# Two-layer trunk: gated linear attention followed by multi-head latent attention

A Trainium2 kernel in Tile, and a series of changes to it. Each change is traced through the code, then its result is given.

The kernel runs a gated linear attention layer and then a latent attention layer over 512 rows of width 2048, each with its norms, gates and output projection. Activations and most weights are split into a float32r high part and a remainder, and `mm3` adds three TensorE products into PSUM; weights arrive in chunks through `raw`, `w_hi` and `w_lo`. ScalarE and VectorE empty the accumulators, while large intermediates share named one-buffer slots (`g0` to `g3`, `b0` to `b25`) and short-lived ones rotate through six `tmp` buffers. Waits follow from the tile accesses, and a tile receives its slot at its first write, once an earlier holder's last access is done. `issue_after` adds ScalarE ordering edges around the Sin table switch.

## The inputs

The reference program's inputs, by name, type and shape:

~~~text
x: float32 [1, 512, 2048]
positions: int32 [1, 512]
l0_pre_norm: float32 [2048]
l0_gla_w_in: float32 [2048, 6160]
l0_gla_w_gk2: float32 [16, 1024]
l0_gla_b_gk: float32 [1024]
l0_gla_g_onorm: float32 [512]
l0_gla_w_out: float32 [2048, 2048]
l0_post_norm: float32 [2048]
l1_pre_norm: float32 [2048]
l1_mla_w_in: float32 [2048, 3136]
l1_mla_g_qa: float32 [512]
l1_mla_w_qb: float32 [512, 3072]
l1_mla_g_kva: float32 [512]
l1_mla_w_kvb: float32 [512, 4096]
l1_mla_w_out: float32 [2048, 2048]
l1_post_norm: float32 [2048]
~~~

## The kernel

This version passes the check below.

~~~python
import math
import numpy as np
import concourse.bass as bass
from concourse import mybir
DT = mybir.dt
F32 = DT.float32
FR = DT.float32r
I32 = DT.int32
U8 = DT.uint8
BF16 = DT.bfloat16
AF = mybir.ActivationFunctionType
ALU = mybir.AluOpType
AX = mybir.AxisListType
P = 128
S = 512
D = 2048
ST = S // P
KT = D // P
EPS = 1e-6
GH = 4
GDK = 256
GDV = 512
GCH = 64
NCH = S // GCH
GRANK = 16
TAU = 16.0
MH = 16
NOPE = 128
ROPE = 64
RANK = 512
RK = RANK // P
SCALE = (NOPE + ROPE) ** -0.5
GQ0, GK0, GV0, GG0, GL0 = 0, 1024, 2048, 4096, 6144
MQ0, MKV0, MR0, MG0 = 0, 512, 1024, 1088
R_BGK, R_GON, R_GQA, R_GKV = 0, 8, 12, 16
NROWS = 20
LN_EXP_SET = 6
MAGIC = 1.5 * 2.0 ** 23
def _parts(value, bits):
    out, rest = [], value
    for b in bits:
        e = math.floor(math.log2(abs(rest))) - b + 1
        part = math.floor(rest / 2.0 ** e) * 2.0 ** e
        out.append(part)
        rest -= part
    out.append(float(np.float32(rest)))
    return out
class Trunk:
    def __init__(self, tc, a):
        self.tc, self.nc, self.a = tc, tc.nc, a
    def slot(self, tag, shape, dtype, name):
        return self.sl.tile(shape, dtype, tag=tag, name=name)
    def tmp(self, shape, dtype, name):
        return self.sl.tile(shape, dtype, tag="tmp", name=name, bufs=6)
    def acc(self, name, last=False):
        if last:
            return self.psm.tile([P, 512], F32, tag="mm_x", name=name, bufs=1)
        return self.psm.tile([P, 512], F32, tag="mm", name=name, bufs=3)
    def chunk(self, w, k0, nk, segs):
        return self.chunk_split(self.chunk_load(w, k0, nk, segs))
    def chunk_load(self, w, k0, nk, segs):
        nc = self.nc
        wd = sum(n for _, n in segs)
        raw = self.wp.tile([P, nk, wd], F32, tag="raw", name="w_raw", bufs=3)
        o = 0
        for c0, n in segs:
            nc.sync.dma_start(
                raw[:, :, o:o + n],
                w[k0 * P:(k0 + nk) * P, c0:c0 + n].rearrange("(k p) n -> p k n", p=P))
            o += n
        return raw
    def chunk_split(self, raw):
        nc = self.nc
        hi = self.wp.tile(list(raw.shape), FR, tag="w_hi", name="w_hi", bufs=4)
        lo = self.wp.tile(list(raw.shape), FR, tag="w_lo", name="w_lo", bufs=4)
        nc.scalar.copy(hi, raw)
        nc.vector.tensor_tensor(lo, raw, hi.bitcast(F32), ALU.subtract)
        return hi, lo
    def mm3(self, out, lh, ll, rh, rl, start, stop):
        t = self.nc.tensor
        t.matmul(out, lh, rh, start=start, stop=False)
        t.matmul(out, ll, rh, start=False, stop=False)
        t.matmul(out, lh, rl, start=False, stop=stop)
    def block_t(self, w, segs, hi, lo, nk, evac):
        nt = sum(n for _, n in segs) // P
        ps = [self.acc(f"acc{t}", t == 3) for t in range(nt)]
        for k0 in range(0, nk, 2):
            wh, wl = self.chunk(w, k0, 2, segs)
            for t in range(nt):
                c = slice(t * P, (t + 1) * P)
                for kk in range(2):
                    k = k0 + kk
                    self.mm3(ps[t], wh[:, kk, c], wl[:, kk, c], hi[:, k, :], lo[:, k, :],
                             k == 0, k == nk - 1)
                if k0 + 2 == nk:
                    evac(t, ps[t])
    def part_s(self, s, k0, w, ps, cols, hi, lo, nk):
        r = slice(s * P, (s + 1) * P)
        for kk in range(w[0].shape[1]):
            k = k0 + kk
            self.mm3(ps[s][:, cols], hi[:, k, r], lo[:, k, r], w[0][:, kk, :], w[1][:, kk, :],
                     k == 0, k == nk - 1)
    def block_s(self, w, c0, width, off, ps, hi, lo, nk, evac=None, resident=False):
        step = 1024 // width
        cols = slice(off, off + width)
        ks = range(0, nk, step)
        if resident:
            ws = [self.chunk(w, k0, step, [(c0, width)]) for k0 in ks]
            for s in range(ST):
                for k0, wt in zip(ks, ws):
                    self.part_s(s, k0, wt, ps, cols, hi, lo, nk)
                if evac is not None:
                    evac(s, ps[s])
        else:
            for k0 in ks:
                wt = self.chunk(w, k0, step, [(c0, width)])
                for s in range(ST):
                    self.part_s(s, k0, wt, ps, cols, hi, lo, nk)
                    if evac is not None and k0 + step == nk:
                        evac(s, ps[s])
    def split_from(self, ps, hi, lo):
        self.nc.scalar.copy(hi, ps)
        self.nc.vector.tensor_tensor(lo, ps, hi.bitcast(F32), ALU.subtract)
    def rstd_of(self, ssq, n, name, width=1):
        r = self.st.tile([P, width], F32, tag="rstd", name=name, bufs=6)
        self.nc.scalar.activation(r, ssq, AF.Ln, scale=1.0 / n, bias=self.eps)
        self.last_norm = self.nc.scalar.activation(r, r, AF.Exp, scale=-0.5)
        return r
    def sumsq(self, src, acc_col):
        self.nc.scalar.activation(self.junk[:, :src.shape[-1]], src, AF.Square, accum_out=acc_col)
    def total(self, parts, name):
        t = self.st.tile([P, 1], F32, tag="ssq", name=name, bufs=4)
        self.nc.vector.tensor_reduce(t, parts, axis=AX.X, op=ALU.add)
        return t
    def build(self):
        tc, a = self.tc, self.a
        from contextlib import ExitStack
        with ExitStack() as ctx:
            pool = lambda name, **k: ctx.enter_context(tc.tile_pool(name=name, **k))
            self.cp = pool("const", bufs=1)
            self.st = pool("stat", bufs=1)
            self.wp = pool("w", bufs=1)
            self.sl = pool("slots", bufs=1)
            self.dr = pool("dr", bufs=1, space=bass.MemoryType.DRAM)
            self.psm = pool("ps_mm", bufs=4, space=bass.MemoryType.PSUM)
            self.pss = pool("ps_sc", bufs=2, space=bass.MemoryType.PSUM)
            self.pst = pool("ps_t", bufs=2, space=bass.MemoryType.PSUM)
            self.act_hi = self.sl.tile([P, KT, S], FR, tag="act_hi", name="act_hi")
            self.act_lo = self.sl.tile([P, KT, S], FR, tag="act_lo", name="act_lo")
            self.x1d = self.dr.tile([S, D], F32, name="x1d")
            self.ln_exp_set()
            self.start()
            self.gla()
            ssq = self.out_proj(a["l0_gla_w_out"], a["l0_post_norm"],
                                lambda k: (self.act_hi[:, k, :], self.act_lo[:, k, :]),
                                self.between)
            self.mla()
            self.out_proj(a["l1_mla_w_out"], a["l1_post_norm"],
                          lambda k: (self.yh[k], self.yl[k]), self.finish)
    def ln_exp_set(self):
        nc = self.nc
        return nc.scalar.add_instruction(mybir.InstLoadActFuncSet(
            name=nc.get_next_instruction_name(), act_func_set_id=LN_EXP_SET, ins=[], outs=[]))
    def start(self):
        nc, a, cp = self.nc, self.a, self.cp
        xs = a["x"][0]
        xt = [self.slot(f"g{s}", [P, D], F32, f"x{s}") for s in range(ST)]
        rows4 = self.tmp([ST, 512], F32, "gain_rows")
        sel = self.tmp([ST, 4 * P], F32, "row_select")
        cf = cp.tile([P, P + 1], F32, name="cf")
        for g in range(4):
            c = slice(g * 512, (g + 1) * 512)
            nc.sync.dma_start(xt[0][:, c], xs[0:P, c])
            if g == 0:
                nc.scalar.dma_start(rows4, a["l0_pre_norm"].rearrange("(r c) -> r c", c=512))
                nc.scalar.dma_start(sel, a["select"])
                nc.scalar.dma_start(cf, a["consts"])
        self.ident, self.invf = cf[:, 0:P], cf[:, P:P + 1]
        self.eps = cp.tile([P, 1], F32, name="eps")
        nc.vector.memset(self.eps, EPS)
        self.junk = cp.tile([P, 512], BF16, name="junk")
        gpre = [self.slot(f"b{16 + i}", [P, 512], F32, f"gpre{i}") for i in range(4)]
        for g in range(4):
            pt = self.pss.tile([P, 512], F32, tag="sc", name="gain_b")
            nc.tensor.matmul(pt, sel[:, g * P:(g + 1) * P], rows4, start=True, stop=True)
            nc.scalar.copy(gpre[g], pt)
        w = a["l0_gla_w_in"]
        load = lambda i: self.chunk_load(w, 4 * i, 4, [(GV0, 256)])
        raws = [load(0)]
        nc.sync.dma_start(xt[1], xs[P:2 * P, :])
        raws += [load(1), load(2)]
        nc.sync.dma_start(xt[2], xs[2 * P:3 * P, :])
        ws = []
        self.v_ps = [self.acc(f"v_acc{s}", s == 3) for s in range(ST)]
        for s in range(ST):
            parts = self.st.tile([P, 4], F32, tag="parts", name="parts", bufs=2)
            for g in range(4):
                self.sumsq(xt[s][:, g * 512:(g + 1) * 512], parts[:, g:g + 1])
            rstd = self.rstd_of(self.total(parts, "x_ssq"), D, "x_rstd")
            self.rows_to_act(s, xt[s], rstd, gpre)
            for i in range(4):
                if s == 0:
                    if i == 3:
                        raws.append(load(3))
                        nc.sync.dma_start(xt[3], xs[3 * P:4 * P, :])
                    ws.append(self.chunk_split(raws[i]))
                self.part_s(s, 4 * i, ws[i], self.v_ps, slice(0, 256), self.act_hi, self.act_lo, KT)
    def constants(self):
        nc, a, cp = self.nc, self.a, self.cp
        q = nc.gpsimd
        posi = self.tmp([P, P], I32, "posi")
        for b in range(ST):
            q.dma_start(posi[b * 32:(b + 1) * 32, :],
                        a["positions"][0:1, b * P:(b + 1) * P].to_broadcast([32, P]))
        cm = cp.tile([P, 2 * P], U8, name="cm")
        mi = self.tmp([P, 2 * P], I32, "masks")
        q.dma_start(mi, a["masks"])
        nc.vector.tensor_copy(cm, mi)
        self.m_past, self.m_future = cm[:, 0:P], cm[:, P:2 * P]
        rows = self.tmp([P, P], F32, "rows")
        for r0, name in ((R_BGK, "l0_gla_b_gk"), (R_GON, "l0_gla_g_onorm"),
                         (R_GQA, "l1_mla_g_qa"), (R_GKV, "l1_mla_g_kva")):
            n = a[name].shape[0] // P
            q.dma_start(rows[r0:r0 + n, :], a[name].rearrange("(r c) -> r c", c=P))
        self.ones = cp.tile([P, P], F32, name="ones")
        nc.gpsimd.memset(self.ones, 1.0)
        big = cp.tile([P, 1], F32, name="big")
        nc.gpsimd.memset(big, -3.0e38)
        self.big = big.to_broadcast([P, P])
        pt = self.pst.tile([P, 512], F32, tag="pt", name="gcols")
        nc.tensor.transpose(pt[:, 0:NROWS], rows[0:NROWS, :], self.ident[0:NROWS, 0:NROWS])
        self.gcol = cp.tile([P, NROWS], F32, name="gcol")
        nc.vector.tensor_copy(self.gcol, pt[:, 0:NROWS])
        with self.tc.issue_after(self.last_norm.ins):
            self.trig(posi, self.invf)
    def trig(self, posi, invf):
        nc, v = self.nc, self.nc.vector
        ang = self.tmp([P, P], F32, "ang")
        k = self.tmp([P, P], F32, "k")
        v.tensor_copy(ang, posi)
        v.tensor_scalar(ang, ang, invf, None, ALU.mult)
        for mult, bits in ((4096.0, (7, 7, 7, 7)), (1.0, (11, 11))):
            v.tensor_scalar(k, ang, 1.0 / (2.0 * math.pi * mult), MAGIC, ALU.mult, ALU.add)
            v.tensor_scalar(k, k, MAGIC, None, ALU.subtract)
            for part in _parts(2.0 * math.pi * mult, bits):
                v.scalar_tensor_tensor(ang, k, -part, ang, ALU.mult, ALU.add)
        lim = float(np.nextafter(np.float32(math.pi), np.float32(0)))
        both = self.tmp([P, 2 * P], F32, "sin_cos")
        sn, cs = both[:, 0:P], both[:, P:2 * P]
        v.tensor_scalar(sn, ang, lim, -lim, ALU.min, ALU.max)
        v.scalar_tensor_tensor(cs, sn, -1.0, sn, ALU.mult, ALU.max)
        v.tensor_scalar(cs, cs, -1.0, math.pi / 2, ALU.mult, ALU.add)
        last = nc.scalar.activation(both, both, AF.Sin)
        with self.tc.issue_after(last.ins):
            self.ln_exp = self.ln_exp_set()
        nsn = self.tmp([P, P], F32, "nsn")
        v.tensor_scalar(nsn, sn, -1.0, None, ALU.mult)
        self.trigd = self.dr.tile([3, ST, 32, P], F32, name="trigd")
        for i, t in enumerate((cs, nsn, sn)):
            nc.gpsimd.dma_start(self.trigd[i].rearrange("b f n -> (b f) n"), t)
    def rows_to_act(self, s, xrow, rstd, gains):
        nc = self.nc
        cols = slice(s * P, (s + 1) * P)
        for g in range(4):
            xn = self.tmp([P, 512], F32, "xn")
            nc.vector.scalar_tensor_tensor(xn, xrow[:, g * 512:(g + 1) * 512], rstd, gains[g],
                                           ALU.mult, ALU.mult)
            pt = self.pst.tile([P, 512], F32, tag="pt", name="xn_t")
            for j in range(4):
                nc.tensor.transpose(pt[:, j * P:(j + 1) * P], xn[:, j * P:(j + 1) * P], self.ident)
            self.split_from(pt.rearrange("p (k n) -> p k n", n=P),
                            self.act_hi[:, 4 * g:4 * g + 4, cols],
                            self.act_lo[:, 4 * g:4 * g + 4, cols])
    def gla(self):
        nc, a = self.nc, self.a
        w = a["l0_gla_w_in"]
        hi, lo = self.act_hi, self.act_lo
        self.vh, self.vl, self.sg = None, None, [None] * GH
        self.constants()
        self.v_begin()
        self.block_s(w, GV0 + 256, 256, 256, self.v_ps, hi, lo, KT, evac=self.v_evac)
        self.gk_low()
        with self.tc.issue_after(self.ln_exp.ins):
            self.decays(0)
        for h in range(GH):
            if h:
                self.gate_block(h)
            self.qk_block(h)
            if h:
                ps = [self.acc(f"v_acc{s}", s == 3) for s in range(ST)]
                self.v_begin()
                self.block_s(w, GV0 + h * GDV, 512, 0, ps, hi, lo, KT, evac=self.v_evac)
            else:
                self.gate_block(h)
            self.scores(h)
            if h + 1 < GH:
                self.decays(h + 1)
            self.values(h)
        for h in range(GH):
            for vt in range(4):
                k = h * 4 + vt
                nc.scalar.copy(hi[:, k, :], self.sg[h][:, vt, :])
                nc.vector.tensor_tensor(lo[:, k, :], self.sg[h][:, vt, :],
                                        hi[:, k, :].bitcast(F32), ALU.subtract)
    def v_begin(self):
        self.vh = [self.slot(f"b{s}", [P, GDV], FR, f"v_hi{s}") for s in range(ST)]
        self.vl = [self.slot(f"b{4 + s}", [P, GDV], FR, f"v_lo{s}") for s in range(ST)]
    def v_evac(self, s, ps):
        self.split_from(ps, self.vh[s], self.vl[s])
    def gk_low(self):
        nc, v, a = self.nc, self.nc.vector, self.a
        raw = self.tmp([P, KT, GRANK], F32, "gkl_raw")
        nc.gpsimd.dma_start(raw, a["l0_gla_w_in"][:, GL0:GL0 + GRANK].rearrange("(k p) n -> p k n", p=P))
        wl = self.slot("g1", [P, KT, 3 * GRANK], FR, "gkl_w")
        nc.gpsimd.memset(wl[:, :, GRANK:2 * GRANK].bitcast(F32), 0.0)
        nc.scalar.copy(wl[:, :, 0:GRANK], raw)
        v.tensor_tensor(wl[:, :, 2 * GRANK:], raw, wl[:, :, 0:GRANK].bitcast(F32), ALU.subtract)
        m = 3 * GRANK
        ps = self.acc("gkl_acc")
        for k in range(KT):
            nc.tensor.matmul(ps[0:m, :], wl[:, k, :], self.act_hi[:, k, :], start=k == 0, stop=False)
            nc.tensor.matmul(ps[0:m, :], wl[:, k, :], self.act_lo[:, k, :], start=False, stop=k == KT - 1)
        A, B, C = slice(0, GRANK), slice(32, 32 + GRANK), slice(64, 64 + GRANK)
        w2 = self.slot("b24", [96, 512], F32, "w2a"), self.slot("b20", [96, 512], F32, "w2b")
        both = self.slot("g3", [96, 1024 + S], FR, "gk2_r")
        self.w2, self.g2 = both[:, 0:1024], both[:, 1024:]
        for i, t in enumerate(w2):
            c = slice(i * 512, (i + 1) * 512)
            nc.gpsimd.memset(t, 0.0)
            for r in (A, B, C):
                nc.gpsimd.dma_start(t[r, :], a["l0_gla_w_gk2"][:, c])
            nc.scalar.copy(self.w2[:, c], t)
            v.tensor_tensor(self.w2[B, c], t[B, :], self.w2[B, c].bitcast(F32), ALU.subtract)
        g = self.tmp([GRANK, S], F32, "gkl")
        nc.scalar.copy(g, ps[B, :])
        v.tensor_tensor(g, ps[A, :], g, ALU.add)
        nc.gpsimd.memset(self.g2.bitcast(F32), 0.0)
        nc.scalar.copy(self.g2[A, :], g)
        nc.scalar.copy(self.g2[B, :], g)
        v.tensor_tensor(self.g2[C, :], g, self.g2[A, :].bitcast(F32), ALU.subtract)
        self.restart = self.slot("b25", [P, S], F32, "restart")
        nc.gpsimd.memset(self.restart, 1.0)
        nc.gpsimd.memset(self.restart.rearrange("p (j t) -> p j t", t=P)[:, :, 0:1], 0.0)
    def decays(self, h):
        nc, v = self.nc, self.nc.vector
        tl = lambda t: t.rearrange("p (j t) -> p j t", t=P)
        names = ("eqm", "ekm", "eqs", "eke")
        self.e = [[self.slot(f"b{14 + 2 * i + d}", [P, S], F32, f"{n}{d}") for d in range(2)]
                  for i, n in enumerate(names)]
        eqm, ekm, eqs, eke = self.e
        tot = self.st.tile([P, 2, 3], F32, tag="tot", name="tot", bufs=1)
        for d in range(2):
            j = h * 2 + d
            bias = self.gcol[:, R_BGK + j:R_BGK + j + 1]
            z = self.pss.tile([P, 512], F32, tag="sc", name="z")
            nc.tensor.matmul(z, self.w2[:, j * P:(j + 1) * P], self.g2, start=True, stop=True)
            t = self.tmp([P, S], F32, "soft")
            nc.scalar.activation(t, z, AF.Abs, bias=bias)
            nc.scalar.activation(t, t, AF.Exp, scale=-1.0)
            nc.scalar.activation(t, t, AF.Ln, bias=1.0)
            b = self.tmp([P, S], F32, "b")
            v.tensor_scalar(b, z, bias, 0.0, ALU.add, ALU.min)
            v.tensor_tensor(t, b, t, ALU.subtract)
            v.tensor_tensor_scan(b, self.restart, t, 0.0, ALU.mult, ALU.add)
            nc.scalar.activation(eqs[d], b, AF.Exp, scale=1.0 / TAU)
            v.tensor_tensor(tl(t), tl(b), tl(b)[:, :, GCH - 1:GCH].to_broadcast([P, ST, P]), ALU.subtract)
            nc.scalar.activation(eqm[d], t, AF.Exp, scale=1.0 / TAU)
            nc.scalar.activation(ekm[d], t, AF.Exp, scale=-1.0 / TAU)
            u = self.tmp([P, S], F32, "to_end")
            v.tensor_tensor(tl(u), tl(b)[:, :, P - 1:P].to_broadcast([P, ST, P]), tl(b), ALU.subtract)
            nc.scalar.activation(eke[d], u, AF.Exp, scale=1.0 / TAU)
            ends = tl(b)[:, 1:3, P - 1]
            v.tensor_copy(tot[:, d, 0::2], ends)
            v.tensor_tensor(tot[:, d, 1:2], tot[:, d, 0:1], tot[:, d, 2:3], ALU.add)
        self.between_tiles = self.st.tile([P, 2, 3], F32, tag="btw", name="btw", bufs=1)
        nc.scalar.activation(self.between_tiles, tot, AF.Exp, scale=1.0 / TAU)
    def qk_block(self, h):
        v = self.nc.vector
        eqm, ekm, eqs, eke = self.e
        def evac(t, ps):
            d = t % 2
            if t < 2:
                v.scalar_tensor_tensor(eqm[d], ps, GDK ** -0.5, eqm[d], ALU.mult, ALU.mult)
                v.scalar_tensor_tensor(eqs[d], ps, GDK ** -0.5, eqs[d], ALU.mult, ALU.mult)
            else:
                v.tensor_tensor(ekm[d], ps, ekm[d], ALU.mult)
                v.tensor_tensor(eke[d], ps, eke[d], ALU.mult)
        self.block_t(self.a["l0_gla_w_in"], [(GQ0 + h * GDK, GDK), (GK0 + h * GDK, GDK)],
                     self.act_hi, self.act_lo, KT, evac)
    def silu(self, out, ps):
        nc = self.nc
        g = self.tmp([P, 512], F32, "gate")
        nc.vector.tensor_scalar(g, ps, -85.0, None, ALU.max)
        nc.scalar.activation(out, g, AF.Exp, scale=-1.0)
        nc.scalar.activation(out, out, AF.Ln, bias=1.0)
        nc.scalar.activation(out, out, AF.Exp, scale=-1.0)
        nc.vector.tensor_tensor(out, out, g, ALU.mult)
    def gate_block(self, h):
        self.sg[h] = self.slot(f"g{h}", [P, 4, S], F32, f"sg{h}")
        self.block_t(self.a["l0_gla_w_in"], [(GG0 + h * GDV, GDV)], self.act_hi, self.act_lo, KT,
                     lambda t, ps: self.silu(self.sg[h][:, t, :], ps))
    def scores(self, h):
        nc, v, te = self.nc, self.nc.vector, self.nc.tensor
        qm, km, qs, ke = self.e
        qf = [self.slot(f"b{22 + d}", [P, 384], F32, f"qf{d}") for d in range(2)]
        for d in range(2):
            for i, c in enumerate((2, 3, 3)):
                v.tensor_scalar(qf[d][:, i * P:(i + 1) * P], qs[d][:, c * P:(c + 1) * P],
                                self.between_tiles[:, d, i:i + 1], None, ALU.mult)
        self.at_h = [self.slot(f"b{8 + i}", [P, n], FR, f"at_h{i}") for i, n in enumerate((512, 384, 384))]
        self.at_l = [self.slot(f"b{11 + i}", [P, n], FR, f"at_l{i}") for i, n in enumerate((512, 384, 384))]
        at = lambda t, j: (t[0], t[1], t[2][:, 0:256], t[2][:, 256:384])[j]
        pa = self.pss.tile([P, 512], F32, tag="sc", name="a_diag")
        for j in range(ST):
            c = slice(j * P, (j + 1) * P)
            for d in range(2):
                te.matmul(pa[:, c], km[d][:, c], qm[d][:, c], start=d == 0, stop=d == 1)
        dg = self.tmp([P, ST, P], F32, "a_dg")
        nc.gpsimd.memset(dg, 0.0)
        v.copy_predicated(dg, self.m_past[:, None, :].to_broadcast([P, ST, P]),
                          pa.rearrange("p (j c) -> p j c", c=P))
        for j in range(ST):
            hi, lo = at(self.at_h, j)[:, 0:P], at(self.at_l, j)[:, 0:P]
            nc.scalar.copy(hi, dg[:, j, :])
            v.tensor_tensor(lo, dg[:, j, :], hi.bitcast(F32), ALU.subtract)
        p0 = self.pss.tile([P, 512], F32, tag="sc", name="a_off0")
        p1 = self.pss.tile([P, 512], F32, tag="sc", name="a_off1")
        for ps, j, q, o, n in ((p0, 0, lambda d: qs[d][:, P:2 * P], 0, P),
                               (p0, 0, lambda d: qf[d][:, 0:2 * P], P, 2 * P),
                               (p1, 1, lambda d: qs[d][:, 2 * P:3 * P], 0, P),
                               (p1, 1, lambda d: qf[d][:, 2 * P:3 * P], P, P),
                               (p1, 2, lambda d: qs[d][:, 3 * P:4 * P], 2 * P, P)):
            for d in range(2):
                te.matmul(ps[:, o:o + n], ke[d][:, j * P:(j + 1) * P], q(d), start=d == 0, stop=d == 1)
        self.split_from(p0[:, 0:384], self.at_h[0][:, P:512], self.at_l[0][:, P:512])
        self.split_from(p1[:, 0:256], self.at_h[1][:, P:384], self.at_l[1][:, P:384])
        self.split_from(p1[:, 256:384], self.at_h[2][:, P:256], self.at_l[2][:, P:256])
    def values(self, h):
        nc, v, te = self.nc, self.nc.vector, self.nc.tensor
        at = lambda t, j: (t[0], t[1], t[2][:, 0:256], t[2][:, 256:384])[j]
        sg = self.sg[h]
        ssq = self.tmp([P, S], F32, "o_ssq")
        for vt in range(4):
            c = slice(vt * P, (vt + 1) * P)
            po = self.pst.tile([P, 512], F32, tag="pt", name="o_t")
            for j in range(ST):
                self.mm3(po[:, j * P:], self.vh[j][:, c], self.vl[j][:, c], at(self.at_h, j),
                         at(self.at_l, j), j == 0, j == ST - 1)
            if vt == 0:
                nc.scalar.activation(ssq, po, AF.Square)
            else:
                sq = self.tmp([P, S], F32, "o_sq")
                nc.scalar.activation(sq, po, AF.Square)
                v.tensor_tensor(ssq, ssq, sq, ALU.add)
            v.tensor_tensor(sg[:, vt, :], po, sg[:, vt, :], ALU.mult)
        pn = self.pst.tile([P, 512], F32, tag="pt", name="o_norm")
        te.matmul(pn, self.ones, ssq, start=True, stop=True)
        r = self.tmp([P, S], F32, "o_rstd")
        nc.scalar.activation(r, pn, AF.Ln, scale=1.0 / GDV, bias=self.eps)
        nc.scalar.activation(r, r, AF.Exp, scale=-0.5)
        for vt in range(4):
            g = self.gcol[:, R_GON + vt:R_GON + vt + 1]
            v.scalar_tensor_tensor(sg[:, vt, :], sg[:, vt, :], g, r, ALU.mult, ALU.mult)
    def out_proj(self, w, gpost, y_of, then):
        nc, v = self.nc, self.nc.vector
        class Part:
            def __init__(s_, i): s_.i = i
            def __getitem__(s_, key):
                p, k, r = key
                return y_of(k)[s_.i][:, r]
        hi, lo = Part(0), Part(1)
        gp = [self.gain_slots(f"b{16 + i}") for i in range(4)]
        for i in range(4):
            nc.gpsimd.dma_start(gp[i], gpost[None, i * 512:(i + 1) * 512].to_broadcast([P, 512]))
        self.yo = [None] * ST
        parts = [self.st.tile([P, 5], F32, tag=f"yparts{s}", name=f"yparts{s}") for s in range(ST)]
        def evac(i, c0, n, off):
            def f(s, ps):
                if self.yo[s] is None:
                    self.yo[s] = self.slot(f"g{s}", [P, D], F32, f"yo{s}")
                self.sumsq(ps[:, off:off + n], parts[s][:, i:i + 1])
                b = c0 // 512
                v.tensor_tensor(self.yo[s][:, c0:c0 + n], ps[:, off:off + n],
                                gp[b][:, c0 - b * 512:c0 - b * 512 + n], ALU.mult)
                if i == 4:
                    then(s, self.yo[s], self.rstd_of(self.total(parts[s], "y_ssq"), D, "y_rstd"))
            return f
        for i in range(3):
            ps = [self.acc(f"yo_acc{s}", s == 3) for s in range(ST)]
            self.block_s(w, i * 512, 512, 0, ps, hi, lo, KT, evac=evac(i, i * 512, 512, 0))
        ps = [self.acc(f"yo_acc{s}", s == 3) for s in range(ST)]
        self.block_s(w, 1536, 256, 0, ps, hi, lo, KT, evac=evac(3, 1536, 256, 0))
        self.block_s(w, 1792, 256, 256, ps, hi, lo, KT, evac=evac(4, 1792, 256, 256), resident=True)
    def gain_slots(self, tag):
        return self.slot(tag, [P, 512], F32, "gain")
    def between(self, s, yo, rstd):
        nc, v, a = self.nc, self.nc.vector, self.a
        if s == 0:
            self.gpre = [self.slot(f"b{20 + i}", [P, 512], F32, f"gpre{i}") for i in range(4)]
            for i in range(4):
                nc.gpsimd.dma_start(self.gpre[i],
                                    a["l1_pre_norm"][None, i * 512:(i + 1) * 512].to_broadcast([P, 512]))
        r = slice(s * P, (s + 1) * P)
        parts = self.st.tile([P, 4], F32, tag="parts", name="parts", bufs=2)
        for g in range(4):
            c = slice(g * 512, (g + 1) * 512)
            xo = self.slot(f"b{(s * 4 + g) % 8}", [P, 512], F32, "xo")
            nc.gpsimd.dma_start(xo, a["x"][0, r, c])
            v.scalar_tensor_tensor(yo[:, c], yo[:, c], rstd, xo, ALU.mult, ALU.add)
            self.sumsq(yo[:, c], parts[:, g:g + 1])
        nc.sync.dma_start(self.x1d[r, :], yo)
        r1 = self.rstd_of(self.total(parts, "x1_ssq"), D, "x1_rstd")
        self.rows_to_act(s, yo, r1, self.gpre)
    def finish(self, s, yo, rstd):
        nc, v, a = self.nc, self.nc.vector, self.a
        r = slice(s * P, (s + 1) * P)
        for g in range(4):
            c = slice(g * 512, (g + 1) * 512)
            xo = self.tmp([P, 512], F32, "xo")
            nc.gpsimd.dma_start(xo, self.x1d[r, c])
            v.scalar_tensor_tensor(yo[:, c], yo[:, c], rstd, xo, ALU.mult, ALU.add)
            nc.sync.dma_start(a["out"][0, r, c], yo[:, c])
    def mla(self):
        nc, a = self.nc, self.a
        w = a["l1_mla_w_in"]
        hi, lo = self.act_hi, self.act_lo
        cq = self.latent_begin(0, "cq")
        ps = [self.acc(f"cq_acc{s}", s == 3) for s in range(ST)]
        self.block_s(w, MQ0, 256, 0, ps, hi, lo, KT, resident=True)
        self.block_s(w, MQ0 + 256, 256, 256, ps, hi, lo, KT, evac=self.latent_evac)
        self.latent_end(cq, R_GQA)
        ckv = self.latent_begin(8, "ckv")
        ps = [self.acc(f"ckv_acc{s}", s == 3) for s in range(ST)]
        self.block_s(w, MKV0, 512, 0, ps, hi, lo, KT, evac=self.latent_evac)
        self.latent_end(ckv, R_GKV)
        self.cq, self.ckv = cq, ckv
        self.key_rope()
        self.gates = []
        for g in range(4):
            t = self.slot(f"g{g}", [P, 4, S], F32, f"msg{g}")
            self.gates.append(t)
            self.block_t(w, [(MG0 + g * 512, 512)], hi, lo, KT,
                         lambda i, ps, t=t: self.silu(t[:, i, :], ps))
        self.yh, self.yl = [None] * MH, [None] * MH
        self.project(0)
        for p in range(MH // 2):
            self.attend(p)
            if p + 1 < MH // 2:
                self.project(p + 1)
        for h in range(MH):
            if h < 1:
                th, tl = self.slot("b24", [P, S], FR, "y_hi"), self.slot("b25", [P, S], FR, "y_lo")
            elif h < 9:
                th = self.slot(f"b{2 * h - 2}", [P, S], FR, "y_hi")
                tl = self.slot(f"b{2 * h - 1}", [P, S], FR, "y_lo")
            elif h < 10:
                th, tl = self.slot("b22", [P, S], FR, "y_hi"), self.slot("b23", [P, S], FR, "y_lo")
            else:
                th, tl = hi[:, h - 10, :], lo[:, h - 10, :]
            y = self.gates[h // 4][:, h % 4, :]
            nc.scalar.copy(th, y)
            nc.vector.tensor_tensor(tl, y, th.bitcast(F32), ALU.subtract)
            self.yh[h], self.yl[h] = th, tl
    def latent_begin(self, b0, name):
        self.lat_rows = []
        return ([self.slot(f"b{b0 + k}", [P, S], FR, f"{name}_hi{k}") for k in range(RK)],
                [self.slot(f"b{b0 + 4 + k}", [P, S], FR, f"{name}_lo{k}") for k in range(RK)])
    def latent_evac(self, s, ps):
        ssq = self.st.tile([P, 1], F32, tag="ssq", name="lat_ssq", bufs=4)
        self.sumsq(ps, ssq)
        r = self.rstd_of(ssq, RANK, "lat_rstd")
        t = self.tmp([P, RANK], F32, "lat_row")
        self.nc.vector.tensor_scalar(t, ps, r, None, ALU.mult)
        self.lat_rows.append(t)
    def latent_end(self, dst, row):
        nc = self.nc
        for k in range(RK):
            pt = self.pst.tile([P, 512], F32, tag="pt", name="lat_t")
            for s in range(ST):
                nc.tensor.transpose(pt[:, s * P:(s + 1) * P], self.lat_rows[s][:, k * P:(k + 1) * P],
                                    self.ident)
            g = self.gcol[:, row + k:row + k + 1]
            nc.scalar.activation(dst[0][k], pt, AF.Copy, scale=g)
            nc.vector.scalar_tensor_tensor(dst[1][k], pt, g, dst[0][k].bitcast(F32), ALU.mult,
                                           ALU.subtract)
    def key_rope(self):
        nc, v, a = self.nc, self.nc.vector, self.a
        self.cos = self.slot("b22", [P, S], F32, "cos")
        self.sin = self.slot("b23", [P, S], F32, "sin")
        for i in range(4):
            r = slice(32 * i, 32 * i + 32)
            nc.gpsimd.dma_start(self.cos[r, :].rearrange("f (b n) -> f b n", n=P),
                                self.trigd[0].rearrange("b f n -> f b n"))
            nc.gpsimd.dma_start(self.sin[r, :].rearrange("f (b n) -> f b n", n=P),
                                self.trigd[1 + i % 2].rearrange("b f n -> f b n"))
        ps = self.acc("kr_acc")
        for c in range(2):
            raw = self.wp.tile([P, 8, ROPE], F32, tag="raw", name="kr_raw", bufs=3)
            nc.sync.dma_start(raw, a["l1_mla_w_in"][c * 8 * P:(c + 1) * 8 * P, MR0:MR0 + ROPE]
                              .rearrange("(k p) n -> p k n", p=P))
            wt = self.wp.tile([P, 8, 2 * ROPE], FR, tag="w_hi", name="kr_w", bufs=4)
            nc.scalar.copy(wt[:, :, 0:ROPE], raw)
            v.tensor_tensor(wt[:, :, ROPE:], raw, wt[:, :, 0:ROPE].bitcast(F32), ALU.subtract)
            for kk in range(8):
                k = c * 8 + kk
                nc.tensor.matmul(ps, wt[:, kk, :], self.act_hi[:, k, :], start=k == 0, stop=False)
                nc.tensor.matmul(ps, wt[:, kk, :], self.act_lo[:, k, :], start=False, stop=k == KT - 1)
        H = slice(0, ROPE)
        t = self.tmp([P, S], F32, "kr_t")
        nc.scalar.copy(t[H], ps[ROPE:P, :])
        v.tensor_tensor(t[H], ps[H, :], t[H], ALU.add)
        sw = self.tmp([P, S], F32, "kr_sw")
        nc.scalar.copy(sw[0:32], t[32:64])
        nc.scalar.copy(sw[32:64], t[0:32])
        v.tensor_tensor(t[H], t[H], self.cos[H], ALU.mult)
        v.tensor_tensor(sw[H], sw[H], self.sin[H], ALU.mult)
        v.tensor_tensor(t[H], t[H], sw[H], ALU.add)
        self.kr_done = t
    def key_rope_split(self):
        nc, v, t = self.nc, self.nc.vector, self.kr_done
        kh, kl = self.act_hi[:, 14, :], self.act_lo[:, 14, :]
        H, L = slice(0, ROPE), slice(ROPE, P)
        nc.scalar.copy(kh[H], t[H])
        v.tensor_tensor(kl[H], t[H], kh[H].bitcast(F32), ALU.subtract)
        nc.scalar.copy(kh[L], kh[H].bitcast(F32))
        nc.scalar.copy(kl[L], kl[H].bitcast(F32))
        self.krh, self.krl = kh, kl
    def pair_chunk(self, w, c0, hd, cut, k0):
        nc = self.nc
        raw = self.wp.tile([P, 2, 2 * hd], F32, tag="raw", name="pw_raw", bufs=3)
        for h in range(2):
            src = w[k0 * P:(k0 + 2) * P, c0 + h * hd:c0 + (h + 1) * hd].rearrange("(k p) n -> p k n", p=P)
            nc.sync.dma_start(raw[:, :, h * cut:(h + 1) * cut], src[:, :, 0:cut])
            o = 2 * cut + h * (hd - cut)
            nc.sync.dma_start(raw[:, :, o:o + hd - cut], src[:, :, cut:])
        hi = self.wp.tile([P, 2, 2 * hd], FR, tag="w_hi", name="pw_hi", bufs=4)
        lo = self.wp.tile([P, 2, 2 * hd], FR, tag="w_lo", name="pw_lo", bufs=4)
        nc.scalar.copy(hi, raw)
        nc.vector.tensor_tensor(lo, raw, hi.bitcast(F32), ALU.subtract)
        return hi, lo
    def project(self, p):
        nc, v, a = self.nc, self.nc.vector, self.a
        par = p % 2
        if p == 0:
            self.key_rope_split()
            self.pairs = {}
        ah, al = self.act_hi, self.act_lo
        b = par * 6
        qn = [(ah[:, b + i, :], al[:, b + i, :]) for i in range(2)]
        kn = [(ah[:, b + 2 + i, :], al[:, b + 2 + i, :]) for i in range(2)]
        vv = [(ah[:, b + 4 + s // 2, (s % 2) * 256:(s % 2) * 256 + 256],
               al[:, b + 4 + s // 2, (s % 2) * 256:(s % 2) * 256 + 256]) for s in range(ST)]
        qr = [ah[:, 12 + par, :], al[:, 12 + par, :]]
        self.pairs[p] = (qn, kn, vv, qr)
        ps = [self.acc(f"q_acc{i}") for i in range(3)]
        ch = [self.pair_chunk(a["l1_mla_w_qb"], p * 2 * (NOPE + ROPE), NOPE + ROPE, NOPE, k0)
              for k0 in (0, 2)]
        for i in (2, 0, 1):
            c = slice(i * P, (i + 1) * P)
            for k in range(RK):
                wh, wl = ch[k // 2]
                self.mm3(ps[i], wh[:, k % 2, c], wl[:, k % 2, c], self.cq[0][k], self.cq[1][k],
                         k == 0, k == RK - 1)
            if i < 2:
                self.split_from(ps[i], *qn[i])
            else:
                sw = self.tmp([P, S], F32, "qr_sw")
                for g in range(4):
                    nc.scalar.copy(sw[32 * g:32 * g + 32], ps[i][32 * (g ^ 1):32 * (g ^ 1) + 32, :])
                t = self.tmp([P, S], F32, "qr_t")
                v.tensor_tensor(t, ps[i], self.cos, ALU.mult)
                v.tensor_tensor(sw, sw, self.sin, ALU.mult)
                v.tensor_tensor(t, t, sw, ALU.add)
                A, B = slice(0, ROPE), slice(ROPE, P)
                nc.scalar.copy(qr[0][A], t[A])
                v.tensor_tensor(qr[0][B], t[A], qr[0][A].bitcast(F32), ALU.subtract)
                nc.scalar.copy(qr[1][B], t[B])
                v.tensor_tensor(qr[1][A], t[B], qr[1][B].bitcast(F32), ALU.subtract)
        ch = [self.pair_chunk(a["l1_mla_w_kvb"], p * 4 * NOPE, 2 * NOPE, NOPE, k0) for k0 in (0, 2)]
        for i in range(2):
            pk = self.acc(f"k_acc{i}")
            c = slice(i * P, (i + 1) * P)
            for k in range(RK):
                wh, wl = ch[k // 2]
                self.mm3(pk, wh[:, k % 2, c], wl[:, k % 2, c], self.ckv[0][k], self.ckv[1][k],
                         k == 0, k == RK - 1)
            self.split_from(pk, *kn[i])
        for s2 in range(2):
            pv = self.acc(f"v_acc{s2}")
            for i in range(2):
                r = slice((s2 * 2 + i) * P, (s2 * 2 + i + 1) * P)
                for k in range(RK):
                    wh, wl = ch[k // 2]
                    self.mm3(pv[:, i * 256:(i + 1) * 256], self.ckv[0][k][:, r], self.ckv[1][k][:, r],
                             wh[:, k % 2, 256:512], wl[:, k % 2, 256:512], k == 0, k == RK - 1)
            self.split_from(pv, ah[:, b + 4 + s2, :], al[:, b + 4 + s2, :])
    def attend(self, p):
        nc, v, te = self.nc, self.nc.vector, self.nc.tensor
        qn, kn, vv, qr = self.pairs[p]
        for hh in range(2):
            h = 2 * p + hh
            probs = []
            for i in range(ST):
                n = (i + 1) * P
                r = slice(i * P, n)
                if (4 * hh + i) % 3 == 2:
                    sc = self.acc("sc_x", True)
                else:
                    sc = self.pss.tile([P, 512], F32, tag="sc", name="sc")
                self.mm3(sc[:, 0:n], qn[hh][0][:, r], qn[hh][1][:, r], kn[hh][0][:, 0:n],
                         kn[hh][1][:, 0:n], True, False)
                te.matmul(sc[:, 0:n], qr[hh][:, r], self.krh[:, 0:n], start=False, stop=False)
                te.matmul(sc[:, 0:n], qr[hh][:, r], self.krl[:, 0:n], start=False, stop=True)
                v.copy_predicated(sc[:, r], self.m_future, self.big)
                m = self.st.tile([P, 1], F32, tag="mx", name="mx", bufs=4)
                v.tensor_reduce(m, sc[:, 0:n], axis=AX.X, op=ALU.max)
                nm = self.st.tile([P, 1], F32, tag="nmx", name="nmx", bufs=4)
                v.tensor_scalar(nm, m, -SCALE, None, ALU.mult)
                pr = self.tmp([P, S], F32, "pr")
                sm = self.st.tile([P, 1], F32, tag="sm", name="sm", bufs=4)
                nc.scalar.activation(pr[:, 0:n], sc[:, 0:n], AF.Exp, scale=SCALE, bias=nm, accum_out=sm)
                rs = self.st.tile([P, 1], F32, tag="rs", name="rs", bufs=4)
                v.reciprocal(rs, sm)
                nc.scalar.activation(pr[:, 0:n], pr[:, 0:n], AF.Copy, scale=rs)
                probs.append(pr)
            th = [self.slot(f"b{16 + i}", [P, n], FR, f"pt_h{i}") for i, n in enumerate((512, 384, 384))]
            tl = [self.slot(f"b{19 + i}", [P, n], FR, f"pt_l{i}") for i, n in enumerate((512, 384, 384))]
            for g, js in enumerate(((0,), (1,), (2, 3))):
                pt = self.pst.tile([P, 512], F32, tag="pt", name="pt")
                o = 0
                for j in js:
                    for i in range(j, ST):
                        te.transpose(pt[:, o:o + P], probs[i][:, j * P:(j + 1) * P], self.ident)
                        o += P
                self.split_from(pt[:, 0:o], th[g], tl[g])
            at = lambda t, j: (t[0], t[1], t[2][:, 0:256], t[2][:, 256:384])[j]
            po = self.pst.tile([P, 512], F32, tag="pt", name="o_t")
            for j in range(ST):
                c = slice(hh * P, (hh + 1) * P)
                self.mm3(po[:, j * P:], vv[j][0][:, c], vv[j][1][:, c], at(th, j), at(tl, j),
                         j == 0, j == ST - 1)
            y = self.gates[h // 4][:, h % 4, :]
            v.tensor_tensor(y, po, y, ALU.mult)
_INS = ["x", "positions", "l0_pre_norm", "l0_gla_w_in", "l0_gla_w_gk2", "l0_gla_b_gk",
        "l0_gla_g_onorm", "l0_gla_w_out", "l0_post_norm", "l1_pre_norm", "l1_mla_w_in",
        "l1_mla_g_qa", "l1_mla_w_qb", "l1_mla_g_kva", "l1_mla_w_kvb", "l1_mla_w_out", "l1_post_norm"]
def _constants():
    cf = np.zeros((P, P + 1), np.float32)
    cf[:, 0:P] = np.eye(P, dtype=np.float32)
    inv = 10000.0 ** (-np.arange(0, ROPE, 2, dtype=np.float64) / ROPE)
    cf[:, P] = np.tile(inv.astype(np.float32), 4)
    i, j = np.arange(P)[:, None], np.arange(P)[None, :]
    masks = np.zeros((P, 2 * P), np.int32)
    masks[:, 0:P] = i <= j
    masks[:, P:] = j > i
    return {"consts": cf, "masks": masks,
            "select": np.repeat(np.eye(ST, dtype=np.float32), P, axis=1)}
def kernel(**inputs):
    import concourse.bacc as bacc
    import concourse.tile as tile
    from concourse.bass_utils import run_bass_kernel_spmd
    nc = bacc.Bacc("TRN2", target_bir_lowering=False, num_devices=1)
    given = {n: np.ascontiguousarray(inputs[n]) for n in _INS}
    given.update(_constants())
    arrays, a = {}, {}
    for n, x in given.items():
        arrays[f"in_{n}_dram"] = x
        a[n] = nc.dram_tensor(f"in_{n}_dram", x.shape, DT.from_np(x.dtype), kind="ExternalInput").ap()
    a["out"] = nc.dram_tensor("out_0_dram", (1, S, D), F32, kind="ExternalOutput").ap()
    with tile.TileContext(nc, schedule_with_timeline_sim=True) as tc:
        Trunk(tc, a).build()
    r = run_bass_kernel_spmd(nc, [arrays], core_ids=[0])
    return r.results[0]["out_0_dram"]
~~~

## The check

Each version is built for the chip and then run in the instruction-level simulator with its race detector on. The run must end, and the outputs must be finite and agree with the reference within bounds. A version can fail by a data race (a PSUM bank conflict among them), a semaphore race, a deadlock, NaN or inf, wrong values, a read of memory that it has not written, or a refusal by the build. The simulator fills memory that was never written with NaN and refuses most reads of bytes that still belong to an earlier tile. Tile gives a tile its slot at its first write; tiles of one tag take their slots in the order in which the code first writes them, while other ready work may be reordered; a deadlock over slots is found when the kernel is built.

## Change 1, to the kernel above

~~~diff
--- before.py
+++ after.py
@@ -52,10 +52,8 @@
         return self.sl.tile(shape, dtype, tag=tag, name=name)
     def tmp(self, shape, dtype, name):
         return self.sl.tile(shape, dtype, tag="tmp", name=name, bufs=6)
-    def acc(self, name, last=False):
-        if last:
-            return self.psm.tile([P, 512], F32, tag="mm_x", name=name, bufs=1)
-        return self.psm.tile([P, 512], F32, tag="mm", name=name, bufs=3)
+    def acc(self, name):
+        return self.psm.tile([P, 512], F32, tag="mm", name=name)
     def chunk(self, w, k0, nk, segs):
         return self.chunk_split(self.chunk_load(w, k0, nk, segs))
     def chunk_load(self, w, k0, nk, segs):
@@ -83,7 +81,7 @@
         t.matmul(out, lh, rl, start=False, stop=stop)
     def block_t(self, w, segs, hi, lo, nk, evac):
         nt = sum(n for _, n in segs) // P
-        ps = [self.acc(f"acc{t}", t == 3) for t in range(nt)]
+        ps = [self.acc(f"acc{t}") for t in range(nt)]
         for k0 in range(0, nk, 2):
             wh, wl = self.chunk(w, k0, 2, segs)
             for t in range(nt):
@@ -191,7 +189,7 @@
         raws += [load(1), load(2)]
         nc.sync.dma_start(xt[2], xs[2 * P:3 * P, :])
         ws = []
-        self.v_ps = [self.acc(f"v_acc{s}", s == 3) for s in range(ST)]
+        self.v_ps = [self.acc(f"v_acc{s}") for s in range(ST)]
         for s in range(ST):
             parts = self.st.tile([P, 4], F32, tag="parts", name="parts", bufs=2)
             for g in range(4):
@@ -245,12 +243,13 @@
             for part in _parts(2.0 * math.pi * mult, bits):
                 v.scalar_tensor_tensor(ang, k, -part, ang, ALU.mult, ALU.add)
         lim = float(np.nextafter(np.float32(math.pi), np.float32(0)))
-        both = self.tmp([P, 2 * P], F32, "sin_cos")
-        sn, cs = both[:, 0:P], both[:, P:2 * P]
+        sn = self.tmp([P, P], F32, "sn")
         v.tensor_scalar(sn, ang, lim, -lim, ALU.min, ALU.max)
+        cs = self.tmp([P, P], F32, "cs")
         v.scalar_tensor_tensor(cs, sn, -1.0, sn, ALU.mult, ALU.max)
         v.tensor_scalar(cs, cs, -1.0, math.pi / 2, ALU.mult, ALU.add)
-        last = nc.scalar.activation(both, both, AF.Sin)
+        nc.scalar.activation(cs, cs, AF.Sin)
+        last = nc.scalar.activation(sn, sn, AF.Sin)
         with self.tc.issue_after(last.ins):
             self.ln_exp = self.ln_exp_set()
         nsn = self.tmp([P, P], F32, "nsn")
@@ -287,7 +286,7 @@
                 self.gate_block(h)
             self.qk_block(h)
             if h:
-                ps = [self.acc(f"v_acc{s}", s == 3) for s in range(ST)]
+                ps = [self.acc(f"v_acc{s}") for s in range(ST)]
                 self.v_begin()
                 self.block_s(w, GV0 + h * GDV, 512, 0, ps, hi, lo, KT, evac=self.v_evac)
             else:
@@ -486,9 +485,9 @@
                     then(s, self.yo[s], self.rstd_of(self.total(parts[s], "y_ssq"), D, "y_rstd"))
             return f
         for i in range(3):
-            ps = [self.acc(f"yo_acc{s}", s == 3) for s in range(ST)]
+            ps = [self.acc(f"yo_acc{s}") for s in range(ST)]
             self.block_s(w, i * 512, 512, 0, ps, hi, lo, KT, evac=evac(i, i * 512, 512, 0))
-        ps = [self.acc(f"yo_acc{s}", s == 3) for s in range(ST)]
+        ps = [self.acc(f"yo_acc{s}") for s in range(ST)]
         self.block_s(w, 1536, 256, 0, ps, hi, lo, KT, evac=evac(3, 1536, 256, 0))
         self.block_s(w, 1792, 256, 256, ps, hi, lo, KT, evac=evac(4, 1792, 256, 256), resident=True)
     def gain_slots(self, tag):
@@ -525,12 +524,12 @@
         w = a["l1_mla_w_in"]
         hi, lo = self.act_hi, self.act_lo
         cq = self.latent_begin(0, "cq")
-        ps = [self.acc(f"cq_acc{s}", s == 3) for s in range(ST)]
+        ps = [self.acc(f"cq_acc{s}") for s in range(ST)]
         self.block_s(w, MQ0, 256, 0, ps, hi, lo, KT, resident=True)
         self.block_s(w, MQ0 + 256, 256, 256, ps, hi, lo, KT, evac=self.latent_evac)
         self.latent_end(cq, R_GQA)
         ckv = self.latent_begin(8, "ckv")
-        ps = [self.acc(f"ckv_acc{s}", s == 3) for s in range(ST)]
+        ps = [self.acc(f"ckv_acc{s}") for s in range(ST)]
         self.block_s(w, MKV0, 512, 0, ps, hi, lo, KT, evac=self.latent_evac)
         self.latent_end(ckv, R_GKV)
         self.cq, self.ckv = cq, ckv
@@ -703,10 +702,7 @@
             for i in range(ST):
                 n = (i + 1) * P
                 r = slice(i * P, n)
-                if (4 * hh + i) % 3 == 2:
-                    sc = self.acc("sc_x", True)
-                else:
-                    sc = self.pss.tile([P, 512], F32, tag="sc", name="sc")
+                sc = self.pss.tile([P, 512], F32, tag="sc", name="sc")
                 self.mm3(sc[:, 0:n], qn[hh][0][:, r], qn[hh][1][:, r], kn[hh][0][:, 0:n],
                          kn[hh][1][:, 0:n], True, False)
                 te.matmul(sc[:, 0:n], qr[hh][:, r], self.krh[:, 0:n], start=False, stop=False)
@@ -721,7 +717,7 @@
                 nc.scalar.activation(pr[:, 0:n], sc[:, 0:n], AF.Exp, scale=SCALE, bias=nm, accum_out=sm)
                 rs = self.st.tile([P, 1], F32, tag="rs", name="rs", bufs=4)
                 v.reciprocal(rs, sm)
-                nc.scalar.activation(pr[:, 0:n], pr[:, 0:n], AF.Copy, scale=rs)
+                v.tensor_scalar(pr[:, 0:n], pr[:, 0:n], rs, None, ALU.mult)
                 probs.append(pr)
             th = [self.slot(f"b{16 + i}", [P, n], FR, f"pt_h{i}") for i, n in enumerate((512, 384, 384))]
             tl = [self.slot(f"b{19 + i}", [P, n], FR, f"pt_l{i}") for i, n in enumerate((512, 384, 384))]
@@ -767,7 +763,7 @@
         arrays[f"in_{n}_dram"] = x
         a[n] = nc.dram_tensor(f"in_{n}_dram", x.shape, DT.from_np(x.dtype), kind="ExternalInput").ap()
     a["out"] = nc.dram_tensor("out_0_dram", (1, S, D), F32, kind="ExternalOutput").ap()
-    with tile.TileContext(nc, schedule_with_timeline_sim=True) as tc:
+    with tile.TileContext(nc) as tc:
         Trunk(tc, a).build()
     r = run_bass_kernel_spmd(nc, [arrays], core_ids=[0])
     return r.results[0]["out_0_dram"]
~~~

This change takes every `acc` tile from one four-buffer `mm` tag, keeps all `sc` tiles in `pss`, splits `sin_cos` into `sn` and `cs`, moves the `pr` scaling to VectorE, and drops `schedule_with_timeline_sim`. Two things are to be checked: whether the `ln_exp_set` load issued after `last` follows both Sin activations, and whether four `mm` buffers cover all accumulators live at once.

`issue_after(last.ins)` ties the load to the activation on `sn`. The activation on `cs` works on another tile, so this edge leaves its order against the load open. The load has `ins=[], outs=[]` and touches no tile. The Trainium skill's page "ScalarE: Activation LUTs" says that a back-end pass puts a table load before every activation that needs one. In either order both Sins have their table and the values are the same; `trigd` copies follow the writes of `cs`, `nsn` and `sn`.

`psm` has `bufs=4`, and a [P, 512] F32 tile is one bank, so `mm`, `pss` and `pst` use 4 + 2 + 2 = 8 banks. `start` opens four `v_acc` tiles, which `v_evac` reads before `gkl_acc` is written. `block_t` opens 512 / 128 = 4, and each `block_s` list has ST = 4. Each next group is first written after the previous group's last read in code order, so no release waits on a later tile. In `attend` the Exp, the last read of each `sc`, is coded before the next row starts, so two buffers rotate.

Verdict: it passes the check.

Result: the version passed the check.

## Change 2, to the kernel above

~~~diff
--- before.py
+++ after.py
@@ -245,12 +245,13 @@
             for part in _parts(2.0 * math.pi * mult, bits):
                 v.scalar_tensor_tensor(ang, k, -part, ang, ALU.mult, ALU.add)
         lim = float(np.nextafter(np.float32(math.pi), np.float32(0)))
-        both = self.tmp([P, 2 * P], F32, "sin_cos")
-        sn, cs = both[:, 0:P], both[:, P:2 * P]
+        sn = self.tmp([P, P], F32, "sn")
         v.tensor_scalar(sn, ang, lim, -lim, ALU.min, ALU.max)
+        cs = self.tmp([P, P], F32, "cs")
         v.scalar_tensor_tensor(cs, sn, -1.0, sn, ALU.mult, ALU.max)
         v.tensor_scalar(cs, cs, -1.0, math.pi / 2, ALU.mult, ALU.add)
-        last = nc.scalar.activation(both, both, AF.Sin)
+        nc.scalar.activation(cs, cs, AF.Sin)
+        last = nc.scalar.activation(sn, sn, AF.Sin)
         with self.tc.issue_after(last.ins):
             self.ln_exp = self.ln_exp_set()
         nsn = self.tmp([P, P], F32, "nsn")
~~~

This change gives `sn` and `cs` their own `tmp` tiles in `trig` and replaces the single Sin activation by two, with `last` naming the one on `sn`. Two things are to be checked: whether the six `tmp` buffers suffice for the tiles live in `trig`, and whether the `ln_exp_set` load ordered after `last` also comes after the Sin activation on `cs`.

`constants` and `trig` first write eight `tmp` tiles in the order `posi`, `masks`, `rows`, `ang`, `k`, `sn`, `cs`, `nsn`. The first six can fill the six buffers, so `cs` and `nsn` need two releases. `posi` is last read by `v.tensor_copy(ang, posi)`, `masks` by the copy into `cm`, and `rows` by the transpose, all coded before `cs`. `ang` ends with the write of `sn`, and `k` with the last reduction step. At `nsn` three tiles are live, and no release depends on a later tile, so six buffers suffice.

`last` is the activation on `sn`, and the inner `issue_after` gives the load an edge to it; the `cs` activation works on another tile, so its order against the load stays open. The load is built with `ins=[], outs=[]`. The Trainium skill's page "ScalarE: Activation LUTs" says a back-end pass puts a load before every activation that needs one. A `cs` Sin behind the load still receives its table. The cost is in table switches, and `trigd` reads the same cosines.

Verdict: it passes the check.

Result: the version passed the check.

## Change 3, to the kernel above

~~~diff
--- before.py
+++ after.py
@@ -83,7 +83,7 @@
         t.matmul(out, lh, rl, start=False, stop=stop)
     def block_t(self, w, segs, hi, lo, nk, evac):
         nt = sum(n for _, n in segs) // P
-        ps = [self.acc(f"acc{t}", t == 3) for t in range(nt)]
+        ps = [self.acc(f"acc{t}") for t in range(nt)]
         for k0 in range(0, nk, 2):
             wh, wl = self.chunk(w, k0, 2, segs)
             for t in range(nt):
~~~

This change makes `block_t` request all its accumulators, including the fourth, from the `mm` tag instead of taking the fourth from `mm_x`. Two things are to be checked: whether the accumulators that `block_t` holds open through its `k0` loop fit the buffers of tag `mm`, and whether `mm` buffers left by neighbouring blocks are released before `block_t` first writes them.

`qk_block(0)` is the first `block_t` call. Its two segments of 256 columns give nt = 4, while `mm` has `bufs=3`. At k0 = 0, `acc0`, `acc1` and `acc2` take the three buffers, and the first matmul into `acc3` waits. `evac` reads an accumulator only when `k0 + 2 == nk`, at k0 = 14, the eighth chunk.

Chunks k0 = 0, 2, 4 and 6 fill the four `w_hi` buffers, and each still has `acc3` matmuls to serve. Chunk 8 gets no `w_hi`; its raw tile and those of chunks 10 and 12 fill the three `raw` buffers, so chunk 14 cannot load. `acc0` needs chunk 14, the chunks need `w_hi` buffers that `acc3` must free, and `acc3` needs `acc0` to leave `mm`. The circle is closed.

Among the neighbours, `v_acc0` to `v_acc2` are read by `v_evac`, and `gkl_acc` by the two lines that form `g`, all coded before `qk_block(0)`. All three `mm` buffers reach the block free, and it still stops on its own fourth accumulator.

Verdict: it deadlocks.

Result: the version deadlocked.

~~~text
DeadlockException: Deadlock detected!
Tile w_hi_1048 (needed by I-1050, InstTensorCopy from kernel.py::76) is waiting for a slot of tag 'w_hi' (without tag= or offset=, a tile's tag is its name) of pool 'w' (bufs=4); all of that tag's slots are held by w_hi_1017, w_hi_924, w_hi_955, w_hi_986.
Tile w_raw_1138 (needed by I-1139, InstDMACopy from kernel.py::67) is waiting for a slot of tag 'raw' of pool 'w' (bufs=3); all of that tag's slots are held by w_raw_1045, w_raw_1076, w_raw_1107.
Tile acc3_920 (needed by I-946, InstMatmult from kernel.py::81) is waiting for a slot of tag 'mm' of pool 'ps_mm' (bufs=3); all of that tag's slots are held by acc0_917, acc1_918, acc2_919.
If the tiles on a line above must be live at the same time, raise bufs= for their tag or give some of them another tag.
[cut]
~~~

## Change 4, on top of change 1

~~~diff
--- before.py
+++ after.py
@@ -310,7 +310,7 @@
         nc, v, a = self.nc, self.nc.vector, self.a
         raw = self.tmp([P, KT, GRANK], F32, "gkl_raw")
         nc.gpsimd.dma_start(raw, a["l0_gla_w_in"][:, GL0:GL0 + GRANK].rearrange("(k p) n -> p k n", p=P))
-        wl = self.slot("g1", [P, KT, 3 * GRANK], FR, "gkl_w")
+        wl = self.slot("g3", [P, KT, 3 * GRANK], FR, "gkl_w")
         nc.gpsimd.memset(wl[:, :, GRANK:2 * GRANK].bitcast(F32), 0.0)
         nc.scalar.copy(wl[:, :, 0:GRANK], raw)
         v.tensor_tensor(wl[:, :, 2 * GRANK:], raw, wl[:, :, 0:GRANK].bitcast(F32), ALU.subtract)
~~~

This change places the `gkl_w` tile of `gk_low` in slot `g3` instead of `g1`, so it precedes the `gk2_r` tile in that slot. Two things are to be checked: whether the reads of `x3` in `start` can finish before `gkl_w` is first written, and whether the `gkl_acc` matmuls can finish with `gkl_w` without needing anything that waits for `gk2_r`.

`x3` enters `g3` by the DMA in `start` and is read in trip s = 3 by four `sumsq` calls and by four `scalar_tensor_tensor` calls in `rows_to_act`. These reads use `rstd`, `gpre` and `tmp` buffers that earlier code supplies, and all of `start` is coded before `gk_low`. The memset that first writes `gkl_w` waits on earlier instructions alone. `gkl_w` needs 16 × 48 × 4 = 3072 bytes per partition, and `x3` had 8192.

The 32 matmuls into `gkl_acc` read `gkl_w`, `act_hi` and `act_lo`. `gkl_acc` is the fifth tile of tag `mm` and takes a buffer that `v_evac` frees in the `block_s` call before `gk_low`. `gk2_r` is first written by `nc.scalar.copy(self.w2[:, c], t)`, coded after these matmuls. `gkl_w` therefore leaves `g3` without needing `gk2_r`.

The next holder follows too. The last read of `gk2_r` is in `decays(3)`, coded in trip h = 2, and `gate_block(3)` writes `sg3` in trip h = 3.

Verdict: it passes the check.

Result: the version passed the check.

## Change 5, on top of change 1

~~~diff
--- before.py
+++ after.py
@@ -52,8 +52,10 @@
         return self.sl.tile(shape, dtype, tag=tag, name=name)
     def tmp(self, shape, dtype, name):
         return self.sl.tile(shape, dtype, tag="tmp", name=name, bufs=6)
-    def acc(self, name):
-        return self.psm.tile([P, 512], F32, tag="mm", name=name)
+    def acc(self, name, last=False):
+        if last:
+            return self.psm.tile([P, 512], F32, tag="mm_x", name=name, bufs=1)
+        return self.psm.tile([P, 512], F32, tag="mm", name=name, bufs=3)
     def chunk(self, w, k0, nk, segs):
         return self.chunk_split(self.chunk_load(w, k0, nk, segs))
     def chunk_load(self, w, k0, nk, segs):
~~~

This change gives `acc` a `last` parameter again, with a one-buffer `mm_x` tag when it is set and a three-buffer `mm` tag otherwise, and leaves the callers as they are. Two things are to be checked: whether the `mm_x` and `mm` buffers fit PSUM beside `pss` and `pst`, and whether the accumulators that `start`, `block_t` and `block_s` keep open together fit the buffers their calls select.

The callers pass no `last`, so every accumulator comes from `mm` with `bufs=3`, one bank each. With two banks in `pss` and two in `pst` that makes 7 of the 8 banks that the Trainium skill's page "PSUM — Partial Sum Buffer" gives, so space is sufficient.

`start` opens four `v_acc` tiles. Trips s = 0, 1 and 2 take the three `mm` buffers, and in trip s = 3 the first matmul into `v_acc3` waits. The first three are freed by `v_evac`, which runs in the `block_s` call over `GV0 + 256` at k0 = 12. That call must split four chunks of its own, but `ws[0]` to `ws[3]` hold the four `w_hi` buffers until `part_s` reads them for s = 3. Its first three raw tiles fill `raw`, and its fourth load waits too. `v_acc3` needs `v_evac`, `v_evac` needs `w_hi`, and `w_hi` needs the `v_acc3` matmuls.

`block_t` and the later `block_s` lists also open four, but their tiles follow `v_acc3` in tag `mm`, so `start` stops first.

Verdict: it deadlocks.

Result: the version deadlocked.

~~~text
DeadlockException: Deadlock detected!
Tile w_raw_744 (needed by I-745, InstDMACopy from kernel.py::67) is waiting for a slot of tag 'raw' of pool 'w' (bufs=3); all of that tag's slots are held by w_raw_582, w_raw_636, w_raw_690.
Tile w_hi_584 (needed by I-586, InstTensorCopy from kernel.py::76) is waiting for a slot of tag 'w_hi' (without tag= or offset=, a tile's tag is its name) of pool 'w' (bufs=4); all of that tag's slots are held by w_hi_173, w_hi_189, w_hi_205, w_hi_224.
Tile v_acc3_126 (needed by I-474, InstMatmult from kernel.py::81) is waiting for a slot of tag 'mm' of pool 'ps_mm' (bufs=3); all of that tag's slots are held by v_acc0_123, v_acc1_124, v_acc2_125.
If the tiles on a line above must be live at the same time, raise bufs= for their tag or give some of them another tag.
  line 768, in kernel: with tile.TileContext(nc) as tc:
~~~
